# A change to a kernel

A Trainium2 kernel in Tile. Each change is traced through the code before it is run; then its result is given, and at the end why.

## The inputs

From the reference program:

~~~python
D_MODEL = 1024
BATCH = 1
SEQ = 4096
DEPTH = 1
ATTN_HEADS = 8
ATTN_KV_HEADS = 2
ATTN_HEAD_DIM = 64
Q_PER_KV = ATTN_HEADS // ATTN_KV_HEADS
WINDOW = 128
ATTN_BLOCK = WINDOW
ATTN_WIDTH = ATTN_HEADS * ATTN_HEAD_DIM
KV_WIDTH = ATTN_KV_HEADS * ATTN_HEAD_DIM
HGRN_HEADS = 4
HGRN_KEY_DIM = 128
HGRN_VAL_DIM = 128
HGRN_WIDTH = HGRN_HEADS * HGRN_VAL_DIM
HGRN_KEY_WIDTH = HGRN_HEADS * HGRN_KEY_DIM
HGRN_CHUNK = 32
MIX_WIDTH = ATTN_WIDTH + HGRN_WIDTH
IN_SPLITS = [ATTN_WIDTH, KV_WIDTH, KV_WIDTH, HGRN_KEY_WIDTH, HGRN_KEY_WIDTH, HGRN_WIDTH, HGRN_WIDTH]
IN_WIDTH = sum(IN_SPLITS)
N_GROUPS = 4
EXPERTS_PER_GROUP = 8
N_EXPERTS = N_GROUPS * EXPERTS_PER_GROUP
TOP_K = 2
EXPERT_FF = D_MODEL // 4
NORM_EPS = 1e-6
NEG_INF = -1e30
kernel_name = "hymba_swa_sink_hgrn2_hmoe_layer"
_drawn_inputs = setup_inputs
def setup_inputs(seed: int = 0) -> dict:
    key = jax.random.key(seed)
    ks = jax.random.split(key, 24)
    f32 = jnp.float32
    L, D = DEPTH, D_MODEL
    def nrm(k, shape, scale):
        return jax.random.normal(k, shape, f32) * scale
    return {
        "x": nrm(ks[0], (BATCH, SEQ, D), 1.0),
        "c": nrm(ks[1], (BATCH, D), 1.0),
        "ln1_pre": 1.0 + nrm(ks[2], (L, D), 0.02),
        "ln1_post": 1.0 + nrm(ks[3], (L, D), 0.02),
        "ln2_pre": 1.0 + nrm(ks[4], (L, D), 0.02),
        "ln2_post": 1.0 + nrm(ks[5], (L, D), 0.02),
        "w_ada": nrm(ks[6], (L, D, 6 * D), 0.25 * D ** -0.5),
        "b_ada": nrm(ks[7], (L, 6 * D), 0.01),
        "w_in": nrm(ks[8], (L, D, IN_WIDTH), D ** -0.5),
        "attn_sinks": nrm(ks[9], (L, ATTN_HEADS), 0.5),
        "attn_out_norm": 1.0 + nrm(ks[10], (L, ATTN_WIDTH), 0.02),
        "hgrn_lb": nrm(ks[11], (L + 1, HGRN_KEY_WIDTH), 0.1),
        "hgrn_out_norm": 1.0 + nrm(ks[12], (L, HGRN_WIDTH), 0.02),
        "w_out": nrm(ks[13], (L, MIX_WIDTH, D), MIX_WIDTH ** -0.5),
        "w_router_group": nrm(ks[14], (L, D, N_GROUPS), D ** -0.5),
        "b_router_group": nrm(ks[15], (L, N_GROUPS), 0.01),
        "w_router_expert": nrm(ks[16], (L, D, N_EXPERTS), D ** -0.5),
        "b_router_expert": nrm(ks[17], (L, N_EXPERTS), 0.01),
        "w_exp_gate": nrm(ks[18], (L, N_EXPERTS, D, EXPERT_FF), D ** -0.5),
        "w_exp_up": nrm(ks[19], (L, N_EXPERTS, D, EXPERT_FF), D ** -0.5),
        "w_exp_down": nrm(ks[20], (L, N_EXPERTS, EXPERT_FF, D), EXPERT_FF ** -0.5),
    }
def setup_inputs(seed=0):
    import zlib
    import numpy as np
    out = dict(_drawn_inputs(seed))
    spreads = {}
    factors = {'ln1_pre': 4.386,
     'ln1_post': 5.681,
     'ln2_post': 29.891,
     'attn_sinks': 26.608,
     'attn_out_norm': 5.927,
     'hgrn_lb': 8.0,
     'hgrn_out_norm': 7.603,
     'b_router_group': 8.0,
     'b_router_expert': 5.51}
    for name, (base, spread) in spreads.items():
        noise = np.random.default_rng([zlib.crc32(name.encode()), seed]).standard_normal(out[name].shape)
        drawn = base * np.exp(spread * noise) if base else spread * noise
        out[name] = __import__('jax').numpy.asarray(drawn.astype(out[name].dtype))
    for name, factor in factors.items():
        out[name] = (out[name] * factor).astype(out[name].dtype)
    return out
~~~

## The kernel

This version passes the check below. Parts that the changes do not touch are left out, as marked.

~~~python
import math
from contextlib import ExitStack
import concourse.bass as bass
import concourse.tile as tile
from concourse import mybir
from concourse.masks import make_identity
from concourse._compat import with_exitstack
F32 = mybir.dt.float32
F16 = mybir.dt.float16
FR = mybir.dt.float32r
BF = mybir.dt.bfloat16
I32 = mybir.dt.int32
# ... lines 13 to 19 left out
P = 128
D = 1024
# ... lines 22 to 57 left out
        bufs = t.bufs or t.tag_meta.bufs
# ... lines 59 to 104 left out
        psum = any(s[6].space == PSUM for s in rd + wr)
# ... lines 106 to 175 left out
    def __init__(self, clock, pool, shape, dt, name, bufs, more=()):
# ... lines 177 to 180 left out
        self.bufs = len(self.slots)
# ... lines 182 to 207 left out
    def tile(self, shape, dt):
        n = 1
        for d in shape[1:]:
            n *= d
        words = -(-n * SIZE.get(dt, 4) // 4)
        self.used += words
        t = self.flat[:shape[0], self.used - words:self.used].bitcast(dt)
        dims = "abcd"[:len(shape) - 1]
        return t.rearrange("p (%s) -> p %s" % (" ".join(dims), " ".join(dims)), **dict(zip(dims[1:], shape[2:])))
class Layer:
# ... lines 218 to 232 left out
    def copy(self, dst, src, scale=None):
        at, n = self.clock.at, src.free_size()
        if at.get("Activation", 0.0) + n / 1.2 + 50 <= at.get("DVE", 0.0) + n / 0.96 + 66:
            return self.nc.scalar.activation(dst, src, AF.Copy, scale=1.0 if scale is None else scale)
# ... lines 237 to 253 left out
    def rstd(self, pool, ss, n, width, name, bufs=None, also=None):
# ... lines 255 to 263 left out
    def setup(self, ctx):
# ... lines 265 to 273 left out
        self.list_d = d.tile([4 * T, 1], I32, name="list_d")
# ... lines 275 to 277 left out
        cst = self.cst = ctx.enter_context(tc.tile_pool(name="cst", bufs=1))
        self.ident = cst.tile([P, P], F32, name="ident")
        make_identity(nc, self.ident)
        self.mhalf = cst.tile([P, 4], F32, name="mhalf")
        nc.vector.memset(self.mhalf, -0.5)
        self.cum = cst.tile([P, 36], BF, name="cum")
        self.eord = cst.tile([P, 32], I32, name="eord")
        self.place = cst.tile([P, 2, 32], F32, name="place")
        self.pm = cst.tile([32, 32], F32, name="pm")
        self.cap = cst.tile([P, 32], BF, name="cap")
        self.trows = cst.tile([P, 1], I32, name="trows")
        self.spacer = cst.tile([1, 1], F32, name="spacer")
    def pools(self, ctx):
# ... lines 291 to 294 left out
        cst = ctx.enter_context(tc.tile_pool(name="b_c", bufs=1))
        self.gn, self.qsc, self.slope, self.distm = (cst.tile([P, n], F32, name=m) for m, n in (
            ("gn", KC), ("qsc", 4), ("slope", 8), ("distm", 2 * P)))
        self.st2 = {}
    def split16(self, dst_hi, dst_lo, src, scale):
        self.nc.scalar.activation(dst_hi, src, AF.Copy, scale=scale)
        self.nc.vector.scalar_tensor_tensor(dst_lo, src, scale, dst_hi, op0=ALU.mult, op1=ALU.subtract)
    def pow2floor(self, t):
        ti = t.bitcast(I32)
        self.nc.vector.tensor_scalar(ti, ti, 0x7F800000, None, op0=ALU.bitwise_and)
    def start(self, ip, w16h, load_x, h_sum, h_norm, h_flip, h_split, consts):
        nc, a, it, sw, isw, bA, bB, bnd = self.nc, self.a, self.it, self.sw, self.isw, self.bA, self.bB, self.bnd
        ps_j, ps_t, ps_s, ps_o = self.ps
        H, NW = 256, 4
# ... lines 309 to 343 left out
        def high(k, c, eng):
            v = slice(1024 * c, 1024 * c + 1024)
            if eng == "Activation":
                nc.scalar.activation(w16h[:, k, 0, v], wss[k][:, v], AF.Copy, scale=sw[:, k:k + 1])
            else:
                nc.vector.tensor_scalar_mul(w16h[:, k, 0, v], wss[k][:, v], sw[:, k:k + 1])
        def low(k, c):
            v = slice(1024 * c, 1024 * c + 1024)
            nc.vector.scalar_tensor_tensor(w16h[:, k, 1, v], wss[k][:, v], sw[:, k:k + 1], w16h[:, k, 0, v],
                                           op0=ALU.mult, op1=ALU.subtract)
        def ada(c):
            if c % 2 == 0:
                rows.append((ps_s, ps_j)[c // 4].tile([1, 2, H], F32, name=("ps_s", "ps_j")[c // 4]))
            for k in range(KC):
                nc.tensor.matmul(rows[-1][:, c % 2], self.cs[:, k:k + 1], was[c][:, k],
                                 start=(k == 0), stop=(k == KC - 1))
        def flip(i):
            row = ip.tile([1, 2, H], F32, name="row", bufs=2)
            nc.scalar.activation(row[:, 0], rows[i][:, 0], AF.Copy)
# ... lines 363 to 372 left out
        nc.vector.tensor_mul(self.cs, th, cc)
# ... lines 374 to 428 left out
    def feat(self, pool, w, hT, c0):
        pj = pool.tile([P, 2 * P], F32, name="ps_j")
        for k in range(KC):
            for i, (u, v) in enumerate(((0, 0), (0, 1), (1, 0))):
                self.nc.tensor.matmul(pj, w[:, k, u, c0:c0 + P], hT[:, k, v],
# ... lines 434 to 437 left out
    def tok(self, pool, w, hT, t, c0, n):
        pj = pool.tile([P, n], F32, name="ps_j")
        for k in range(KC):
            for i, (u, v) in enumerate(((0, 0), (0, 1), (1, 0))):
                self.nc.tensor.matmul(pj, hT[:, k, v, t * P:(t + 1) * P], w[:, k, u, c0:c0 + n],
# ... lines 443 to 445 left out
    def g_side(self, mp, pool, w16a):
# ... lines 447 to 450 left out
        H = 256
# ... lines 452 to 467 left out
            w = loaded[n]
            yield [w]
            nc.scalar.activation(w, w, AF.Abs, accum_out=am[:, n:n + 1])
            yield 2000.0
        nc.vector.tensor_reduce(sca, am.rearrange("p (k i) -> p k i", i=3), axis=AX.X, op=ALU.add)
        yield
        nc.vector.tensor_mul(sca, sca, self.sw)
        yield
        am = am[:, 0:4]
        nc.vector.tensor_reduce(am[:, 0:1], sca, axis=AX.X, op=ALU.max)
        yield
        nc.gpsimd.partition_all_reduce(am[:, 1:2], am[:, 0:1], P, bass.bass_isa.ReduceOp.max)
        yield
        self.pow2floor(am[:, 1:2])
        nc.vector.tensor_scalar(am[:, 1:2], am[:, 1:2], 2.0 ** -60, 2.0 ** -14, op0=ALU.max, op1=ALU.mult)
        yield
        nc.vector.tensor_mul(self.ita, am[:, 1:2], self.itv)
        self.st2["ita"] = True
        nc.vector.reciprocal(am[:, 2:3], am[:, 1:2])
        yield
        nc.vector.tensor_scalar_mul(sca, self.sw, am[:, 2:3])
        yield
        for k in range(KC):
            for i in range(3):
                load()
                w = loaded[3 * KC + 3 * k + i]
                yield [w]
                sc = sca[:, k:k + 1]
                if i == 2:
                    self.split16(w16a[:, k, 0, 512:], w16a[:, k, 1, 512:], w, sc)
                else:
                    hi, lo = (w16a[:, k, u, 0:512].rearrange("p (j s d) -> p s j d", s=2, d=64)[:, i]
                              for u in range(2))
                    self.split16(hi, lo, w.rearrange("p (j d) -> p j d", d=64), sc)
                yield 2000.0
        self.st2["w16a"] = True
        for n, (i, m, gain, c) in enumerate(mods):
            c0 = m * D + c * H
            acc = mp.tile([P, H], F32, name="m_acc", bufs=1)
            for k in range(KC):
                load()
                w = loaded[6 * KC + n * KC + k]
                yield [w]
                if k == 0:
                    nc.vector.tensor_scalar_mul(acc, w, self.cs[:, 0:1])
                else:
                    nc.vector.scalar_tensor_tensor(acc, w, self.cs[:, k:k + 1], acc, op0=ALU.mult, op1=ALU.add)
                yield 2000.0
            row = mp.tile([1, 2, H], F32, name="m_row", bufs=1)
            nc.scalar.dma_start(row[:, 0], a["b_ada"][:, c0:c0 + H])
            if gain:
                nc.scalar.dma_start(row[:, 1], a[gain][:, c * H:(c + 1) * H])
            yield
            pm = pool.tile([1, H], F32, name="ps_t")
            nc.tensor.matmul(pm, ones, acc, start=True, stop=True)
            r = mp.tile([1, H], F32, name="m_r", bufs=2)
            nc.vector.tensor_add(r, pm, row[:, 0])
            if m == 4:
                nc.vector.scalar_tensor_tensor(r, r, 1.0, row[:, 1], op0=ALU.add, op1=ALU.mult)
            elif gain:
                nc.vector.tensor_mul(r, r, row[:, 1])
            yield
            nc.sync.dma_start(self.mod_d[i][:, c * H:(c + 1) * H], r)
            yield 2000.0
    def sweep1(self, w16a):
        tc, nc, a, T = self.tc, self.nc, self.a, self.T
        NB = 2 * P
        NBLK = T // NB
        with ExitStack() as ctx:
            ent = ctx.enter_context
            cst = ent(tc.tile_pool(name="m_cst", bufs=1))
            sd = ent(tc.tile_pool(name="m_s", bufs=2))
            sm = ent(tc.tile_pool(name="m_sm", bufs=4))
            hp, fq, ik, xp, wp = self.sb
            ps_j, ps_t, ps_s, ps_o = self.ps
            w16 = wp.tile([P, KC, 2, 2048], F16, name="w")
            bA, bB, self.sw, self.isw, self.cs = (cst.tile([P, KC], F32, name=n) for n in ("bA", "bB", "sw", "isw", "cs"))
            self.bA, self.bB = bA, bB
            it = self.it = self.cst.tile([P, 5], F32, name="it")
            itv, ith = self.itv, self.ith = it[:, 0:1], it[:, 2:3]
# ... lines 548 to 554 stand in the diff
            def g_const():
                lbt = cst.tile([P, 2, 4], F32, name="lbt")
                for r in range(2):
# ... lines 558 to 567 stand in the diff
                lw = cst.tile([P, 4, 4], F32, name="lw")
                nc.vector.tensor_max(lw[:, 0], lbt[:, 0], lbt[:, 1])
                nc.vector.tensor_sub(lw[:, 1], lbt[:, 0], lw[:, 0])
                nc.vector.tensor_sub(lw[:, 2], lbt[:, 1], lw[:, 0])
                yield
                nc.scalar.activation(lw[:, 1:3], lw[:, 1:3], AF.Exp)
                yield
                nc.vector.tensor_add(lw[:, 3], lw[:, 1], lw[:, 2])
                yield
                nc.vector.reciprocal(lw[:, 3], lw[:, 3])
                nc.vector.tensor_mul(lw[:, 0], lw[:, 1], lw[:, 3])
                yield
                nc.vector.tensor_scalar(f1, lw[:, 0], -0.5, 0.5, op0=ALU.mult, op1=ALU.add)
                nc.vector.tensor_add(f0, lw[:, 0], f1)
            st = {}
            xf = a["x"][0]
            def load_x(b):
                for t in range(2):
                    x = xp.tile([P, D], F32, name="x", bufs=3)
                    nc.sync.dma_start(x, xf[(2 * b + t) * P:(2 * b + t + 1) * P, :])
                    st["x", 2 * b + t] = x
            def h_sum(b):
                ss = st["ss", b] = sm.tile([P, 2], F32, name="ssx")
                if b:
                    hT = st["h", b] = hp.tile([P, KC, 2, NB], F16, name="hT", bufs=2)
                for t in range(2):
                    junk = (hT[:, 2 * t:2 * t + 2].rearrange("p k u n -> p (k u n)") if b else
                            fq.tile([P, 4 * NB], F32, name="fs", bufs=2))
                    nc.scalar.activation(junk, st["x", 2 * b + t], AF.Square, accum_out=ss[:, t:t + 1])
            def h_norm(b, r, t):
                x = st["x", 2 * b + t]
                nc.vector.tensor_scalar_mul(x, x, r[:, t:t + 1])
            def h_flip(b, kk):
                pt = st["pt", b, kk] = ps_t.tile([P, 2, NB], F32, name="ps_t")
                for k2 in range(2):
                    for t in range(2):
                        k = 2 * kk + k2
                        nc.tensor.transpose(pt[:, k2, t * P:(t + 1) * P],
                                            st["x", 2 * b + t][:, k * P:(k + 1) * P], self.ident)
            def h_split(b, kk):
                hT = st["h", b]
                hf = sd.tile([P, 2, NB], F32, name="hf", bufs=2)
                for k2 in range(2):
                    k = 2 * kk + k2
                    nc.vector.tensor_scalar(hf[:, k2], st["pt", b, kk][:, k2], bA[:, k:k + 1], bB[:, k:k + 1],
                                            op0=ALU.mult, op1=ALU.add)
                yield [hf]
                nc.scalar.activation(hT[:, 2 * kk:2 * kk + 2, 0], hf, AF.Copy)
                yield
                nc.gpsimd.tensor_tensor(hT[:, 2 * kk:2 * kk + 2, 1], hf, hT[:, 2 * kk:2 * kk + 2, 0],
                                        op=ALU.subtract)
            def g_h(b, delay):
                yield delay
                yield [st["x", 2 * b], st["x", 2 * b + 1]]
                h_sum(b)
                yield
                r = self.rstd(sm, st["ss", b], 2, D, "rx")
                yield
                for t in range(2):
                    h_norm(b, r, t)
                    yield
                for kk in range(KC // 2):
                    yield ["ps_t", st["x", 2 * b], st["x", 2 * b + 1]]
                    h_flip(b, kk)
                    yield from h_split(b, kk)
                    yield
                yield from h_done(b)
            def h_done(b):
                hT = st["hT", b] = st["h", b]
                yield [hT]
                nc.sync.dma_start(self.hT_d[b], hT)
            def first_norm():
                r = self.rstd(sm, st["ss", 0], 2, D, "rx")
                for t in range(2):
                    h_norm(0, r, t)
            def first_split(kk):
                if not kk:
                    st["h", 0] = hp.tile([P, KC, 2, NB], F16, name="hT", bufs=2)
                for _ in h_split(0, kk):
                    pass
                if kk + 2 < KC // 2:
                    h_flip(0, kk + 2)
            def g_in(b):
                while ("hT", b) not in st:
                    yield WAIT
                hT = st["hT", b]
                yield [hT]
                while b >= 2 and ("o", 2 * b - 3) not in st:
                    yield WAIT
                fs = fq.tile([P, 4, NB], F32, name="fs", bufs=2)
                for h in range(4):
                    yield from self.feat(ps_j, w16, hT, 512 + h * P)
                    th = pp.tile([P, NB], F32, name="th")
                    nc.scalar.activation(th, self.pj, AF.Tanh, scale=ith)
                    nc.vector.tensor_scalar(fs[:, h], th, f1[:, h:h + 1], f0[:, h:h + 1],
                                            op0=ALU.mult, op1=ALU.add)
                st["f", b] = fs
                qs = hg.tile([P, 4, NB], F32, name="qs", bufs=2)
                for h in range(4):
                    yield from self.feat(ps_j, w16, hT, h * P)
                    th = pp.tile([P, NB], F32, name="th")
                    nc.scalar.activation(th, self.pj, AF.Tanh, scale=ith)
                    qh = pp.tile([P, NB], F32, name="qh")
                    nc.vector.tensor_scalar_mul(qh, self.pj, ith)
                    nc.vector.scalar_tensor_tensor(qs[:, h], th, 1.0, qh, op0=ALU.add, op1=ALU.mult)
                st["q", b] = qs
                for t in range(2):
                    n = 2 * b + t
                    yield from self.tok(ps_j, w16, hT, t, 1024, 512)
                    while n >= 3 and ("o", n - 3) not in st:
                        yield WAIT
                    iv = ik.tile([P, 512], F32, name="iv", bufs=3)
                    nc.scalar.activation(iv, self.pj, AF.Copy, scale=itv)
                    st["i", n] = iv
                    yield from self.tok(ps_j, w16, hT, t, 1536, 512)
                    th = pp.tile([P, 512], F32, name="thg")
                    nc.scalar.activation(th, self.pj, AF.Tanh, scale=ith)
                    gv = pp.tile([P, 512], F32, name="gv", bufs=3)
                    nc.vector.tensor_scalar_mul(gv, self.pj, ith)
# ... lines 687 to 693 stand in the diff
                fs = st["f", b]
                lf = t4()
                yield [fs]
                self.load_act_set(5)
                nc.scalar.activation(lf, fs, AF.Ln)
                self.load_act_set(0)
                yield [lf]
                lff = lf.rearrange("p (c h) n -> p c (h n)", c=2)
                rf = reset.rearrange("p c n -> p (c n)")
                for c in range(2):
                    nc.vector.tensor_tensor_scan(lff[:, c], rf, lff[:, c], 0.0, ALU.mult, ALU.add)
                    yield
                bs = lf.rearrange("p h (s n) -> p (h s) n", n=64)
                dt = t4()
                de = dt.rearrange("p h (s n) -> p (h s) n", n=64)
                nc.vector.tensor_tensor(de, bs, bs[:, :, 31:32].to_broadcast([P, 16, 64]), op=ALU.subtract)
                yield
                ed = t4()
                nc.scalar.activation(ed, dt, AF.Exp)
                nc.scalar.activation(dt, dt, AF.Exp, scale=-1.0)
                be = bs.rearrange("p (x s) n -> p x s n", s=2)
                ar = sm.tile([P, 8, 6], F32, name="ar", bufs=2)
                r0, r1 = be[:, :, 0, 31], be[:, :, 1, 31]
                e0, e1 = be[:, :, 0, 63], be[:, :, 1, 63]
                nc.vector.tensor_copy(ar[:, :, 0], r0)
                nc.vector.tensor_add(ar[:, :, 1], r1, e0)
                nc.vector.tensor_sub(ar[:, :, 3], e1, r1)
                nc.vector.tensor_sub(ar[:, :, 2], e0, r0)
                nc.vector.tensor_add(ar[:, :, 4], ar[:, :, 2], r1)
                nc.vector.tensor_add(ar[:, :, 2], ar[:, :, 2], e1)
                nc.vector.tensor_add(ar[:, :, 5], e0, e1)
                nc.vector.tensor_scalar(fs, fs, -1.0, 1.0, op0=ALU.mult, op1=ALU.add)
                yield [ar]
                nc.scalar.activation(ar, ar, AF.Exp)
# ... lines 728 to 754 stand in the diff
                    while ("i", n) not in st:
                        yield WAIT
                    v = st["i", n]
# ... lines 758 to 778 stand in the diff
                        nc.tensor.transpose(pk[:, h], ke[:, 2 * h + t].rearrange("p s n -> p (s n)"), self.ident)
                    keT = hg.tile([P, 4, P], F32, name="keT", bufs=2)
                    self.copy(keT, pk)
                    yield [keT, v]
                    S = st["S"]
                    pS = ps_s.tile([P, 4, P], F32, name="ps_s")
                    for h in range(4):
                        nc.tensor.matmul(pS[:, h], keT[:, h], v[:, h * P:(h + 1) * P], start=True, stop=True)
                    Sn = hg.tile([P, 4, P], F32, name="S", bufs=2)
                    for h in range(4):
                        nc.vector.scalar_tensor_tensor(Sn[:, h], S[:, h], ar[:, 2 * h + t, 5:6], pS[:, h],
                                                       op0=ALU.mult, op1=ALU.add)
                    st["S"] = Sn
                    yield [aT, S]
                    po = ps_o.tile([P, 4, P], F32, name="ps_o")
                    for h in range(4):
                        nc.tensor.matmul(po[:, h], aT[:, h], v[:, h * P:(h + 1) * P], start=True, stop=False)
                        nc.tensor.matmul(po[:, h], qb[:, 2 * h + t], S[:, h], start=False, stop=True)
                    while ("g", n) not in st:
                        yield WAIT
                    gv = st["g", n]
                    o2 = hg.tile([P, 4, P], F32, name="oh", bufs=2)
                    nc.scalar.activation(o2, po, AF.Square)
                    yield [o2, gv]
                    ss = sm.tile([P, 4], F32, name="ssh")
                    nc.vector.tensor_reduce(ss, o2, axis=AX.X, op=ALU.add)
                    o = hg.tile([P, 4, P], F32, name="oh", bufs=2)
                    nc.vector.tensor_tensor(o, po, gv.rearrange("p (h d) -> p h d", h=4), op=ALU.mult)
                    yield [ss]
                    r = self.rstd(sm, ss, 4, P, "rh")
                    yield
                    nc.vector.tensor_tensor(o, o, r.rearrange("p (h o) -> p h o", o=1).to_broadcast([P, 4, P]),
                                            op=ALU.mult)
                    yield
                    nc.sync.dma_start(self.hg_d[n], o.rearrange("p h d -> p (h d)"))
                    st["o", n] = True
            wv = Weave(self.clock)
            with tc.tile_pool(name="i_p", bufs=1) as ip:
                self.start(ip, w16, load_x, lambda: h_sum(0), first_norm,
                           lambda: [h_flip(0, kk) for kk in range(2)], first_split, g_const)
            wv.add(h_done(0))
            pp = ent(tc.tile_pool(name="m_p", bufs=2))
            hg = ent(tc.tile_pool(name="m_hg", bufs=1))
            S0 = hg.tile([P, 4, P], F32, name="S", bufs=2)
            nc.vector.memset(S0, 0.0)
            st["S"] = S0
            load_x(1)
            gside = self.g_side(sd, ps_t, w16a)
            def slice_side(k):
                for _, v in zip(range(k), gside):
                    yield v
            for b in range(NBLK):
                if b + 1 < NBLK:
                    wv.add(g_h(b + 1, 8000.0))
                else:
                    self.load_h(0)
                    wv.add(self.g_dist(sd))
                wv.add(slice_side(-(-424 // NBLK)))
                wv.add(g_hgrn(b))
                wv.run(g_in(b))
                if b + 2 < NBLK:
                    load_x(b + 2)
            def side():
                yield from gside
                st["side"] = True
            def until():
                while ("o", 2 * NBLK - 1) not in st or "side" not in st:
                    yield next(self.q0, WAIT)
            self.wv, self.q0 = wv, self.g_qkv(0, w16a)
            wv.add(side())
            wv.add(self.g_wo())
            wv.run(until())
    c16 = 2.0 ** -19
    def load_h(self, b):
        hT = self.sb[0].tile([P, KC, 2, 2 * P], F16, name="hT", bufs=2)
        self.nc.sync.dma_start(hT, self.hT_d[b])
        self.st2["hT", b] = hT
    def g_qkv(self, b, w16a):
        st, c16, (_, fq, ik, *_), ps_j = self.st2, self.c16, self.sb, self.ps[0]
        hT = st["hT", b]
# ... lines 859 to 877 left out
        qT = fq.tile([P, 4, 2 * P], F32, name="fs", bufs=2)
# ... lines 879 to 885 left out
    def g_dist(self, pool):
# ... lines 887 to 895 left out
        nc.gpsimd.iota(dist, pattern=[[-1, 2 * P]], base=P, channel_multiplier=1,
# ... lines 897 to 907 left out
        nc.vector.tensor_scalar(far, dist, float(P), big[:, 0:1], op0=ALU.is_ge, op1=ALU.mult)
# ... lines 909 to 913 left out
    def g_wo(self):
# ... lines 915 to 924 left out
        for k in range(KC):
            ws = staged[k]
            yield [ws, gn]
            nc.scalar.activation(wo[:, k, 0], ws, AF.Copy, scale=gn[:, k:k + 1])
# ... lines 929 to 933 left out
    def sweep2(self, w16a):
        tc, nc, a, T, NT = self.tc, self.nc, self.a, self.T, self.NT
        NB = 2 * P
        NBLK = T // NB
# ... lines 938 to 940 left out
        with ExitStack() as ctx:
            ent = ctx.enter_context
            cst = ent(tc.tile_pool(name="n_cst", bufs=1, reuse_waits="tile"))
            at = ent(tc.tile_pool(name="n_at", bufs=1, reuse_waits="tile"))
            op = ent(tc.tile_pool(name="n_o", bufs=2, reuse_waits="tile"))
            sm = ent(tc.tile_pool(name="n_sm", bufs=2, reuse_waits="tile"))
# ... lines 947 to 950 left out
            def const(shape, dt, name):
                return cst.tile(shape, dt, name=name)
            sinkb, br = const([P, 8], F32, "sinkb"), const([P, 36], F32, "br")
            G1, A2, B2 = (const([P, D], F32, f"mod{i}") for i in range(3))
            down, idi = const([P, 8], F32, "down"), const([P, NT], I32, "idi")
# ... lines 956 to 964 left out
            for i, t in ((1, A2), (2, B2), (0, G1)):
                nc.sync.dma_start(t, self.mod_d[i].to_broadcast([P, D]))
            nc.sync.dma_start(br[:, 0:4], self.bcast(a["b_router_group"], 4))
            nc.sync.dma_start(br[:, 4:36], self.bcast(a["b_router_expert"], 32))
            def g_const():
                jp = op.tile([P, P], I32, name="xr")
                nc.gpsimd.iota(jp, pattern=[[1, P]], base=0, channel_multiplier=-1)
# ... lines 972 to 975 left out
                nc.gpsimd.iota(down, pattern=[[-1, 8]], base=8, channel_multiplier=0,
                               allow_small_or_imprecise_dtypes=True)
                nc.gpsimd.iota(idi, pattern=[[P, NT]], base=0, channel_multiplier=1)
# ... lines 979 to 998 left out
                nc.scalar.activation(wr16[:, :, 0], wr, AF.Copy, scale=rs[:, 6:7])
# ... lines 1000 to 1010 left out
                filli = op.tile([P, T // 32], I32, name="xr")
# ... lines 1012 to 1016 left out
            def g_attn(n):
# ... lines 1018 to 1029 left out
                for jj in range(2):
                    ps = [ps_s.tile([P, 2, 2 * P], F32, name="ps_s") for _ in range(2)]
                    for j2 in range(2):
                        for g in range(2):
                            r = slice(64 * g, 64 * g + 64)
# ... lines 1035 to 1074 left out
                def tr(g, kb):
# ... lines 1076 to 1082 left out
                    nc.scalar.activation(pT[g, kb][:, 0], pt, AF.Copy)
                    nc.vector.tensor_tensor(pT[g, kb][:, 1], pt, pT[g, kb][:, 0], op=ALU.subtract)
                mixa = mix[:, 0:512].rearrange("p (h d) -> p h d", d=64)
                def pv(g):
# ... lines 1087 to 1093 left out
                    nc.scalar.activation(o, po[:, :, 1], AF.Copy)
                    yield [mix]
                    nc.vector.tensor_tensor(o, po[:, :, 0], o, op=ALU.add)
                    nc.vector.tensor_tensor(o, o, den[:, 1, 4 * g:4 * g + 4].rearrange("p (h o) -> p h o", o=1)
                                            .to_broadcast([P, 4, 64]), op=ALU.mult)
# ... lines 1099 to 1120 left out
                for kk in (1, 0):
# ... lines 1122 to 1130 left out
                    nc.scalar.activation(hi, pt, AF.Copy)
# ... lines 1132 to 1154 left out
            def g_post(n):
# ... lines 1156 to 1191 left out
                def half(kk):
# ... lines 1193 to 1197 left out
                    nc.scalar.activation(hi, pt, AF.Copy, scale=hsc)
# ... lines 1199 to 1230 left out
            def g_route(m):
# ... lines 1232 to 1235 left out
                def tile(shape, dt, name, bufs=1):
                    return st["end", m].tile(shape, dt) if end else rt.tile(shape, dt, name=name, bufs=bufs)
                lg = st["lgs", m][:, :B]
                l4 = lg[:, :, 0:4]
                def bc(v, n):
                    return v.rearrange("p (b o) -> p b o", o=1).to_broadcast([P, B, n])
                def first(dst, s, v, vmax, n, fi):
                    d = down[:, 8 - n:][:, None, :].to_broadcast([P, B, n])
# ... lines 1244 to 1268 left out
                nc.vector.tensor_tensor(et, lg[:, :, 4:36].rearrange("p b (g e) -> p b e g", g=4),
                                        g1[:, :, None, :].to_broadcast([P, B, 8, 4]), op=ALU.mult)
# ... lines 1271 to 1286 left out
                for c in range(2):
                    nc.vector.tensor_tensor(oh[:, c].rearrange("p b (g e) -> p b g e", g=4),
                                            g1.rearrange("p b (g o) -> p b g o", o=1).to_broadcast([P, B, 4, 8]),
                                            o8[:, c][:, :, None, :].to_broadcast([P, B, 4, 8]), op=ALU.mult)
# ... lines 1291 to 1299 left out
                nc.tensor.matmul(pr, ones, cum[:, None, :].to_broadcast([P, B, 36]), start=False, stop=B == 1)
                for j in range(B - 1):
                    nc.tensor.matmul(pr[:, j + 1:], ones, mm[:, j:j + 1].to_broadcast([P, B - 1 - j, 36]),
# ... lines 1303 to 1306 left out
                cs = tile([P, 36], BF, "cs")
                with nc.allow_low_precision("small integers"):
                    nc.vector.tensor_reduce(cs, mm.rearrange("p b e -> p e b"), axis=AX.X, op=ALU.add)
# ... lines 1310 to 1325 left out
                sl = tile([P, 3, RB], I32, "sl", 2)[:, :, :B]
# ... lines 1327 to 1338 left out
                nc.vector.tensor_add(cum, cum, cs)
# ... lines 1340 to 1354 left out
            def g_order():
                scratch = hp.tile([P, KC, 2, NB], F16, name="hT", bufs=2)
# ... lines 1357 to 1359 left out
                ei, ef = cut(32, 2, I32), cut(32, 2)
                nc.gpsimd.iota(ei[:, 0:1], pattern=[[0, 1]], base=0, channel_multiplier=1)
                col, g32 = cut(32, 32), cut(32, 32)
                nc.gpsimd.iota(col, pattern=[[1, 32]], base=0, channel_multiplier=0,
                               allow_small_or_imprecise_dtypes=True)
                nc.gpsimd.iota(g32.rearrange("p (g e) -> p g e", e=8), pattern=[[1, 4], [0, 8]], base=0,
                               channel_multiplier=0, allow_small_or_imprecise_dtypes=True)
                pi, pj, pt = cut(P, 1, I32), cut(P, 1), cut(P, 1)
                nc.gpsimd.iota(pi, pattern=[[0, 1]], base=0, channel_multiplier=1)
# ... lines 1369 to 1407 left out
                nc.vector.tensor_copy(ew, ef[:, 0:1].to_broadcast([32, P]))
                yield free
                pm4 = cut(32, P)
                nc.vector.tensor_copy(pm4.rearrange("p (r j) -> p r j", j=4),
                                      pm.rearrange("p (r o) -> p r o", o=1).to_broadcast([32, 32, 4]))
# ... lines 1413 to 1443 left out
            nc.vector.tensor_copy(w, counts().to_broadcast([32, P]))
# ... lines 1445 to 1449 left out
    def order(self, cp, rp, rps):
# ... lines 1451 to 1457 left out
        oi = rp.tile([P, 32], I32, name="oi")
# ... lines 1459 to 1464 left out
        self.nover = cp.tile([P, 1], I32, name="nover")
# ... lines 1466 to 1478 left out
        self.tokid = cp.tile([P, P], I32, name="tok")
        nc.vector.tensor_scalar_min(self.tokid, pt[:, 0], float(T - 1))
        yield
        self.yrow = cp.tile([P, P], I32, name="yrow")
        nc.vector.tensor_tensor(self.yrow.rearrange("p (g n) -> p g n", g=4),
                                pt[:, 1].rearrange("p (g n) -> p g n", g=4),
                                gbase[:, 0:4].rearrange("p (g o) -> p g o", o=1).to_broadcast([P, 4, 32]),
# ... lines 1486 to 1488 left out
        self.last = cp.tile([P, 2, 4], I32, name="last")
        nc.vector.tensor_copy(self.last, pt[:, 0:2, P - 4:])
    def over(self, rp):
        nc, T, oc, eid = self.nc, self.T, self.oc, self.place[:, 0]
        pi = rp.tile([P, 1], I32, name="pi")
        nc.gpsimd.iota(pi, pattern=[[0, 1]], base=0, channel_multiplier=1)
# ... lines 1495 to 1507 left out
        nc.vector.tensor_tensor(o2[:, 2].rearrange("p (g e) -> p g e", g=4),
                                oh.rearrange("p (g e) -> p g e", g=4),
                                self.gbase[:, 0:4].rearrange("p (g o) -> p g o", o=1).to_broadcast([P, 4, 8]),
# ... lines 1511 to 1515 left out
    def list_rows(self, cp, rp):
# ... lines 1517 to 1519 left out
        nc.gpsimd.iota(q, pattern=[[P, NT]], base=0, channel_multiplier=1,
# ... lines 1521 to 1523 left out
        gi = rp.tile([P, 4], I32, name="gi")
# ... lines 1525 to 1531 left out
        other = cp.tile([P, 4], I32, name="other")
# ... lines 1533 to 1538 left out
        nc.vector.scalar_tensor_tensor(out, gid[:, 3:4].to_broadcast([P, 4]), float(T), of[:, 0],
# ... lines 1540 to 1549 left out
        for i in range(3):
            t = rp.tile([P, NT], F32, name="tq")
            nc.vector.tensor_scalar(t, q, gbase[:, i + 1:i + 2], step[:, i:i + 1], op0=ALU.is_ge, op1=ALU.mult)
# ... lines 1553 to 1555 left out
        self.lrow = cp.tile([P, NT], I32, name="lrow")
        nc.vector.tensor_copy(self.lrow, row)
    def experts(self):
# ... lines 1559 to 1563 left out
        with ExitStack() as ctx:
# ... lines 1565 to 1591 left out
            def act(pg, pu, C):
# ... lines 1593 to 1595 left out
                nc.scalar.activation(av[:, 0, :C], th, AF.Copy, scale=0.5)
# ... lines 1597 to 1599 left out
            def x_chunk(xc, xg, k, C):
# ... lines 1601 to 1605 left out
                nc.scalar.activation(xc[:, 0, :C], px[:, :C], AF.Copy)
# ... lines 1607 to 1630 left out
            def down(avs, wd, j, m, y, wgt, other=None):
                for c in range(2):
# ... lines 1633 to 1639 left out
                    v = slice(c * 512, c * 512 + 512)
# ... lines 1641 to 1680 left out
            with tc.For_i(0, n_over, 1) as it:
                pidx = self.over(rp)
                of = fp.tile([P, 3], F32, name="of")
                nc.sync.dma_start(of, self.over_d[bass.ds(it, 1), :].to_broadcast([P, 3]))
                oi = fp.tile([P, 4], I32, name="oi")
# ... lines 1686 to 1702 left out
                def split(t, i, f):
                    v, part = pieces(t, ws[i % 2], i, f)
                    for hi, lo, src in part:
                        nc.scalar.activation(hi, src, AF.Copy)
# ... lines 1707 to 1724 left out
            eord = cp.tile([P, 32], I32, name="eord")
            nc.gpsimd.tensor_copy(eord, self.eord)
            G2 = cp.tile([P, D], F32, name="G2")
            nc.scalar.dma_start(G2, self.mod_d[3].to_broadcast([P, D]))
# ... lines 1729 to 1739 left out
            def g_hi():
                for r, i, f in places:
# ... lines 1742 to 1747 left out
                    for p in part:
                        yield ["Activation"]
                        nc.scalar.activation(p[0], p[2], AF.Copy)
# ... lines 1751 to 1833 left out
            ti = cp.tile([P, NT], I32, name="ti")
            def g_list():
# ... lines 1836 to 1840 left out
                none = fp.tile([P, 1], I32, name="none")
# ... lines 1842 to 1900 left out
def kernel_body(ctx, tc, *args):
# ... lines 1902 to 1906 left out
    with tc.tile_pool(name="wa", bufs=1) as wpa:
# ... lines 1908 to 1936 left out
~~~

## The check

Each version is built for the chip and then run in the instruction-level simulator with its race detector on. The run must end, and the outputs must be finite and agree with the reference within bounds. A version can fail by a data race, a semaphore race, a deadlock, NaN or inf, wrong values, a read of memory that it has not written, or a refusal by the build. The simulator fills memory that was never written with NaN and refuses most reads of bytes that still belong to an earlier tile. Tile gives a tile its slot at its first write; tiles of one tag take their slots in the order in which the code first writes them, while other ready work may be reordered; a deadlock over slots is found when the kernel is built.

## Change 1, to the kernel above

~~~diff
--- before.py
+++ after.py
@@ -548,7 +548,7 @@
             self.sca, self.ita = cst.tile([P, KC], F32, name="sca"), it[:, 4:5]
             self.bnd = cst.tile([P, 2, KC], F32, name="bnd")
             reset = cst.tile([P, 8, 64], F32, name="reset")
-            mask = cst.tile([P, 2, 64], I32, name="mask")
+            mask = cst.tile([P, P], I32, name="mask")
             aTb = [cst.tile([P, 4, P], F32, name=f"aT{i}") for i in range(2)]
             f0 = cst.tile([P, 4], F32, name="f0")
             f1 = cst.tile([P, 4], F32, name="f1")
@@ -558,10 +558,9 @@
                     nc.scalar.dma_start(lbt[:, r], a["hgrn_lb"][r].rearrange("(h p) -> p h", p=P))
                 nc.vector.memset(reset, 1.0)
                 nc.vector.memset(reset[:, :, 0:1], 0.0)
-                ji = cst.tile([P, 64], I32, name="ji")
-                nc.gpsimd.iota(ji, pattern=[[1, 64]], base=0, channel_multiplier=-1)
-                for s in range(2):
-                    nc.vector.tensor_scalar(mask[:, s], ji, -64.0 * s, None, op0=ALU.is_ge)
+                ji = cst.tile([P, P], I32, name="ji")
+                nc.gpsimd.iota(ji, pattern=[[1, P]], base=0, channel_multiplier=-1)
+                nc.vector.tensor_scalar(mask, ji, 0.0, None, op0=ALU.is_ge)
                 for t in aTb:
                     nc.vector.memset(t, 0.0)
                 yield
@@ -687,7 +686,7 @@
                     nc.vector.scalar_tensor_tensor(gv, th, 1.0, gv, op0=ALU.add, op1=ALU.mult)
                     st["g", n] = gv
             def t4():
-                return hg.tile([P, 4, NB], F32, name="t4", bufs=4)
+                return hg.tile([P, 4, NB], F32, name="t4", bufs=5)
             def g_hgrn(b):
                 while b and ("o", 2 * b - 1) not in st or ("f", b) not in st:
                     yield WAIT
@@ -728,27 +727,26 @@
                 while ("q", b) not in st:
                     yield WAIT
                 qs = st["q", b]
+                def halves(t):
+                    return t.rearrange("p h (x s n) -> p (h x) s n", s=2, n=64)
+                def decay(i):
+                    return ar[:, :, i:i + 1].to_broadcast([P, 8, 64])
+                yield [dt]
+                kd = t4()
+                nc.vector.tensor_tensor(kd, fs, dt, op=ALU.mult)
                 yield [ed, qs]
-                nc.vector.tensor_mul(qs, qs, ed)
-                yield [dt, qs]
-                k4 = fs.rearrange("p h (x s n) -> p (h x) s n", s=2, n=64)
-                d4 = dt.rearrange("p h (x s n) -> p (h x) s n", s=2, n=64)
-                kh = hg.tile([P, 8, 3, 64], F32, name="kh")
+                kh, qd, q4, e4 = halves(kd), halves(t4()), halves(qs), halves(ed)
+                nc.vector.tensor_tensor(q4[:, :, 1], q4[:, :, 1], e4[:, :, 1], op=ALU.mult)
+                yield
+                nc.vector.tensor_tensor(qd[:, :, 0], q4[:, :, 0], e4[:, :, 0], op=ALU.mult)
+                yield
+                nc.vector.tensor_tensor(qd[:, :, 1], q4[:, :, 1], decay(4), op=ALU.mult)
+                yield
+                ke, qb = halves(t4()), halves(t4())
                 for s in range(2):
-                    nc.vector.tensor_tensor(kh[:, :, 2 * s], k4[:, :, s], d4[:, :, s], op=ALU.mult)
+                    nc.vector.tensor_tensor(ke[:, :, s], kh[:, :, s], decay(2 + s), op=ALU.mult)
                     yield
-                nc.vector.tensor_tensor(kh[:, :, 1], kh[:, :, 0],
-                                        ar[:, :, 4:5].to_broadcast([P, 8, 64]), op=ALU.mult)
-                yield
-                ke = t4().rearrange("p h (x s n) -> p (h x) s n", s=2, n=64)
-                qb = t4().rearrange("p h (x s n) -> p (h x) s n", s=2, n=64)
-                q4 = qs.rearrange("p h (x s n) -> p (h x) s n", s=2, n=64)
-                for s in range(2):
-                    nc.vector.tensor_tensor(ke[:, :, s], kh[:, :, 2 * s],
-                                            ar[:, :, 2 + s:3 + s].to_broadcast([P, 8, 64]), op=ALU.mult)
-                    yield
-                    nc.vector.tensor_tensor(qb[:, :, s], q4[:, :, s],
-                                            ar[:, :, s:s + 1].to_broadcast([P, 8, 64]), op=ALU.mult)
+                    nc.vector.tensor_tensor(qb[:, :, s], (q4 if s else qd)[:, :, s], decay(s), op=ALU.mult)
                     yield
                 for t in range(2):
                     n = 2 * b + t
@@ -758,21 +756,16 @@
                     pa = ps_s.tile([P, 4, P], F32, name="ps_s")
                     for h in range(4):
                         x = 2 * h + t
-                        kx = kh[:, x].rearrange("p s n -> p (s n)")
-                        for s in range(2):
-                            m = 32 + 64 * s
-                            nc.tensor.matmul(pa[0:m, h, 64 * s:64 * s + 64], kx[:, 64 * s:64 * s + m], q4[:, x, s],
-                                             start=True, stop=True)
-                            nc.tensor.matmul(pa[m:m + 32, h, 64 * s + 32:64 * s + 64],
-                                             kx[:, 64 * s + m:64 * s + m + 32], q4[:, x, s, 32:],
+                        for c in range(4):
+                            q = (qd[:, x].rearrange("p s n -> p (s n)")[:, 32 * c:] if c < 2 else
+                                 q4[:, x, 1, 32 * c - 64:])
+                            nc.tensor.matmul(pa[32 * c:32 * c + 32, h, 32 * c:],
+                                             kh[:, x, c // 2, 32 * (c % 2):32 * (c % 2) + 32], q,
                                              start=True, stop=True)
                     aT = aTb[t]
-                    for s in range(2):
-                        m, c0 = 32 + 64 * s, 64 * s
-                        for r, cs in ((slice(0, m), slice(c0, c0 + 64)), (slice(m, m + 32), slice(c0 + 32, c0 + 64))):
-                            nc.vector.copy_predicated(
-                                aT[r, :, cs], mask[r, s, cs.start - c0:][:, None, :]
-                                .to_broadcast([r.stop - r.start, 4, cs.stop - cs.start]), pa[r, :, cs])
+                    for r, c0 in ((slice(0, 64), 0), (slice(64, P), 64)):
+                        nc.vector.copy_predicated(aT[r, :, c0:], mask[r, None, c0:].to_broadcast([64, 4, P - c0]),
+                                                  pa[r, :, c0:])
                     yield 0
                     pk = ps_t.tile([P, 4, P], F32, name="ps_t")
                     for h in range(4):
~~~

### Trace

1. The diff, hunk by hunk.
 - `mask` goes from [P, 2, 64] to [P, P] I32 (512 bytes per partition both times).
 - `ji` goes from [P, 64] to [P, P]; one iota and one `is_ge 0.0` compare replace the loop over `s`.
 - Tag `t4` goes from 4 to 5 slots of [P, 4, 256] F32.
 - In `g_hgrn`, the `kh` tile [P, 8, 3, 64] goes away. `kd` and `qd` are new `t4` tiles, and `ke` and half 0 of `qb` are computed from them. `qs` is scaled in place only in half 1.
 - The `pa` matmuls become four per head, into `pa[32c:32c+32, h, 32c:]`.
 - The `copy_predicated` calls go from four to two, over `pa[0:64, :, 0:]` and `pa[64:128, :, 64:]`.

2. Mask contents. `iota(ji, pattern=[[1, P]], base=0, channel_multiplier=-1)` gives j - p, and the compare gives 1 where j >= p. For p=40: j=39 gives 0, j=40 gives 1, and j=0..31 all give 0. The old form for s=1 tested j' - p >= -64 with j' = j - 64, which is the same condition. VectorE converts integers through fp32, and |j - p| < 128 is exact. The mask is correct and fully written.

3. Space. `kh` frees 8*3*64*4 = 6144 bytes, the fifth `t4` slot adds 4*256*4 = 4096, and `ji` adds 256. The net change is -1792 bytes per partition.

4. Slots of `t4`. Can the order of first writes close a cycle?
 - Block 0: `lf` 0, `dt` 1, `ed` 2, `kd` 3, `qd` 4, then `ke` 0 and `qb` 1.
 - `ke` needs `lf` released. The last uses of `lf` are the `de` subtraction and the `r0..e1` reads that fill `ar`, all traced earlier.
 - `qb` needs `dt` released. Its last read is `tensor_tensor(kd, fs, dt)`, also earlier.
 - Block 1: `lf` takes 2 (`ed`, last read by the `qd` half 0 product), and `dt` and `ed` take the slots of `kd` and `qd`. `g_hgrn` starts there only after `("o", 2 * b - 1)`, so the PE reads of `kh` and `qd` are already traced. Then `kd` takes 0 and `qd` takes 1, the old `ke` and `qb`.
 - No tile waits on a later one, in this block or in a middle one, so there is no deadlock here.

5. Algebra. Let b be the cumulative log decay within a 64-half, with r0, r1 at index 31 and e0, e1 at index 63. `ed` is exp(b-r) and `dt` is exp(r-b).
 - `kd` is k exp(r-b).
 - `qd` half 0 is q exp(b-r0). `qd` half 1 is q exp(b-r1) times exp(e0-r0+r1), that is q exp(b+e0-r0). Against a half 0 key this gives exp(bq+e0-bk), the right decay.
 - For half 1 keys, q4 half 1 gives exp(bq-bk).
 - `ke` uses `decay(2)` = exp(e0-r0+e1) and `decay(3)` = exp(e1-r1), the former values.
 - `qb` uses `qd` with `decay(0)` and `q4` with `decay(1)`, giving exp(b) and exp(b+e0).
 - Does `qd` half 1 read `q4` half 1 after its in-place product? It is traced after it, and Tile orders the read after the write. The values agree with the old ones.

6. Matmul shapes.
 - c=0: keys 0..31 against 128 columns, into rows 0:32, columns 0:128.
 - c=1: rows 32:64, columns 32:128; `q` is the flattened `qd` from 32, 96 wide.
 - c=2: rows 64:96, columns 64:128; `q4[:, x, 1, 0:]`, 64 wide.
 - c=3: rows 96:128, columns 96:128; `q4[:, x, 1, 32:]`, 32 wide.
 Output starts 0/32/64/96 are legal column tiles per the Trainium skill's TensorE page. `pa` is 4*128*4 = 2048 bytes, one bank. Each matmul is a complete group, so a later `start=True` clearing the bank's written-bits in its quadrant leaves the earlier heads' data intact, as the skill's PSUM page states.

7. What the predicated copies read. The first reads `pa[0:64, :, 0:128]`. Rows 0:32 are covered by c=0. Rows 32:64 were written only from column 32, so `pa[32:64, h, 0:32]` is read with no writer for this tile. The second reads `pa[64:128, :, 64:128]`; rows 96:128 were written only from column 96, so `pa[96:128, h, 64:96]` also has no writer. Both hold for every h, t and b.

8. Did the old code have this gap? For s=0 it wrote rows 0:32 × columns 0:64 and rows 32:64 × columns 32:64. For s=1 it wrote rows 0:96 × columns 64:128 and rows 96:128 × columns 96:128. Its four copies used `slice(0, m)` with 64 columns and `slice(m, m + 32)` with the last 32, exactly those rectangles. The removed loop therefore kept every read inside written bytes, and the new pair does not.

9. Does the mask close the gap? It is 0 at p in 32..63, j in 0..31 and at p in 96..127, j in 64..95, so none of those values lands in `aT`, which stays 0 there from its memset. NaN would not spread by selection. The operand `pa[r, :, c0:]` still names the bytes, however, and the instruction's access pattern covers them whatever the predicate says. The mask closes the values, not the access.

10. Whose bytes are they? Tag `ps_s` also holds `pS`, fully written over [P, 4, P] each trip, so on a slot that `pS` had held the uncovered rectangles would still belong to an earlier tile. The check refuses such a read. On a slot never fully written before, they would be never-written memory. Neither case depends on the schedule.

11. Remaining operands. The copies start at partitions 0 and 64, with `pa` in PSUM, the mask in SBUF and a 4-byte output. `mask[r, None, c0:]` broadcasts to [64, 4, P - c0], matching the other two operands. Nothing else fails.

12. Weighing. Algebra, slots, space and matmul shapes hold. The one fault is the enlarged copy over `pa[32:64, :, 0:32]` and `pa[96:128, :, 64:96]`, met at the first chunk of the first block on every schedule. The values themselves would be right because of the mask, so the remaining doubt is whether a masked lane counts as read. The forecast is a refused read of PSUM bytes this tile never wrote.

Verdict before the run: it reads memory that it has not written, or goes out of bounds (chance of passing: 22 in 100).

### Result

The version read memory that it had not written, or went out of bounds.

~~~text
RuntimeError: Attempt to read data for psum tensor ps_s_919 (id: 24) accessed memory that's partially uninitialized
~~~

## Trying a fix

Step 7 found it: the message's psum tensor `ps_s_919` is likely a `pa` tile (tag `ps_s`), "partially uninitialized" because `pa[r, :, c0:]` takes in rows 32:64 × columns 0:32 or rows 96:128 × columns 64:96. Each copy must match one matmul's rectangle.

~~~diff
--- before.py
+++ after.py
@@ -764,6 +764,7 @@
                                              start=True, stop=True)
                     aT = aTb[t]
-                    for r, c0 in ((slice(0, 64), 0), (slice(64, P), 64)):
-                        nc.vector.copy_predicated(aT[r, :, c0:], mask[r, None, c0:].to_broadcast([64, 4, P - c0]),
+                    for c0 in range(0, P, 32):
+                        r = slice(c0, c0 + 32)
+                        nc.vector.copy_predicated(aT[r, :, c0:], mask[r, None, c0:].to_broadcast([32, 4, P - c0]),
                                                   pa[r, :, c0:])
                     yield 0
~~~

Each copy now reads rows 32c to 32c+31 from column 32c, exactly what the four heads' matmuls for that c wrote. The skipped rectangles lie where the mask is 0, and `aT` keeps its memset zeros there. Starts 0, 32, 64 and 96 are shared by all operands, and no space is added. Widening the matmuls instead would form products with growing exponents. What remains is a fault after the first chunk that this one hid; the traced algebra and slots speak against it. Chance of passing: 88 in 100.

The patched version passed the check.

The run confirms that matching each copy to one band's matmuls is enough for the check; the patched version was not run on a chip. A copy need not match one matmul's rectangle, as the try says: each of these spans the four heads' matmuls, and a copy has only to stay within bytes that some matmul wrote. The patch cures the fault and adds no ordering. It gives up the merging of the predicated copies, which number four per chunk again instead of two. The single mask, the `t4` tiles and the matmul shapes of the change stay. No other printed copy out of `pa` needs mending.

## Why change 1 failed

The rule that decides the case is the check's own: the data operand of a `copy_predicated` counts as read over its whole access pattern, whatever the mask says.

A chip would likely not be harmed (not run). `mask` is 0 over both rectangles, so by the predicate `aT` keeps its memset zeros there, just as the passing kernel relies on zero lanes. The removed four copies covered exactly the written rectangles, which protected that kernel.

The trace in hindsight. The forecast was right, and by the right cause. Step 7 decided it, by setting the written columns of each 32-row band against the two copies' operands; step 8 confirmed it from the removed loop. The result settles the doubt left in step 12: a masked lane does count as read. Of the two cases in step 10, the message speaks of uninitialized bytes, not of another tile's; it does not name the instruction or the trip, so the first chunk is likely, not shown. Step 4's finding of no deadlock with five `t4` buffers, step 5's algebra and step 6's shapes recount correctly, and the patched version keeps those lines and passes.

To carry over. When a read of a tile is enlarged, as by merging predicated copies, compare its full operand with all the bytes written to that tile before it; in this check a zero mask does not take bytes out of the read.
